# A change to a kernel

A Trainium2 kernel in Tile. Each change is traced through the code before it is run; then its result is given, and at the end why.

## The inputs

From the reference program:

~~~python
D_MODEL = 2048
BATCH = 1
SEQ = 256
DEPTH = 2
PLE_DIM = 256
NORM_EPS = 1e-6
ROPE_THETA = 10000.0
GDN_HEADS = 8
GDN_DK = 128
GDN_DV = 128
GDN_CONV = 4
GDN_CHUNK = 64
MLA_HEADS = 8
MLA_Q_RANK = 512
MLA_KV_RANK = 512
MLA_NOPE = 128
MLA_ROPE = 64
MLA_V = 128
MLA_BLOCK = 128
RET_HEADS = 8
RET_DK = D_MODEL // RET_HEADS
RET_DV = 2 * RET_DK
RET_CHUNK = 64
D_FF = 5632
FFN_CONV = 3
L0_SPLITS = (GDN_HEADS * GDN_DK, GDN_HEADS * GDN_DK, GDN_HEADS * GDN_DV, GDN_HEADS * GDN_DV,
             GDN_HEADS, GDN_HEADS, MLA_Q_RANK, MLA_KV_RANK, MLA_ROPE)
L0_IN = sum(L0_SPLITS)
L0_MIX = GDN_HEADS * GDN_DV + MLA_HEADS * MLA_V
L1_SPLITS = (RET_HEADS * RET_DK, RET_HEADS * RET_DK, RET_HEADS * RET_DV, RET_HEADS * RET_DV)
L1_IN = sum(L1_SPLITS)
L1_MIX = RET_HEADS * RET_DV
kernel_name = 'hybrid_gdn_mla_retnet_block'
~~~

The reference program's inputs, by name, type and shape:

~~~text
x: float32 [1, 256, 2048]
p: float32 [2, 1, 256, 256]
positions: int32 [1, 256]
l0_attn_norm: float32 [2048]
l0_w_in: float32 [2048, 5200]
l0_gdn_conv: float32 [4, 3072]
l0_gdn_A_log: float32 [8]
l0_gdn_dt_bias: float32 [8]
l0_gdn_norm: float32 [128]
l0_mla_q_norm: float32 [512]
l0_mla_w_uq: float32 [512, 1536]
l0_mla_kv_norm: float32 [512]
l0_mla_w_ukv: float32 [512, 2048]
l0_w_out: float32 [2048, 2048]
l0_ffn_norm: float32 [2048]
l0_ffn_w_up: float32 [2048, 11264]
l0_ffn_conv_w: float32 [3, 11264]
l0_ffn_conv_b: float32 [11264]
l0_ffn_w_down: float32 [5632, 2048]
l0_ple_proj: float32 [256, 2048]
l0_ple_gate_norm: float32 [2048]
l0_ple_gate: float32 [2048, 2048]
l1_attn_norm: float32 [2048]
l1_w_in: float32 [2048, 12288]
l1_ret_norm: float32 [4096]
l1_w_out: float32 [4096, 2048]
l1_ffn_norm: float32 [2048]
l1_ffn_w_up: float32 [2048, 11264]
l1_ffn_conv_w: float32 [3, 11264]
l1_ffn_conv_b: float32 [11264]
l1_ffn_w_down: float32 [5632, 2048]
l1_ple_proj: float32 [256, 2048]
l1_ple_gate_norm: float32 [2048]
l1_ple_gate: float32 [2048, 2048]
final_norm: float32 [2048]
~~~

## The kernel

This version passes the check below. Parts that the changes do not touch are left out, as marked.

~~~python
import math
from collections import deque
from functools import partial
from contextlib import ExitStack
from itertools import chain
import numpy as np
import concourse.bass as bass
import concourse.tile as tile
from concourse import mybir
from concourse._compat import with_exitstack
F32 = mybir.dt.float32
F32R = mybir.dt.float32r
I32 = mybir.dt.int32
AF = mybir.ActivationFunctionType
ALU = mybir.AluOpType
AX = mybir.AxisListType
PSUM = bass.MemoryType.PSUM
P = 128
T1B = 8
PIECE = 1024
GRAIN0 = 512
IDLE = (10, 4)
GRAIN = 1024
T2B = 27
XB = 18
RAWB = 4
WB = 4
PSA = 2
PSB = 4
UNIT = 3
LAG = 2
RET_SHARE = [(2, 7 / 6), (0, 1.0), (2, 1.0), (0, 1.0), (2, 1.0), (0, 1.0), (2, 1.0), (0, 0.25)]
RET_JOINT = 2
RATES = [1.7, 1.1, 1.1, 0.95, 2.8]
D = 2048
S = 256
NH = 2
KB = D // P
CG = 4
EPS = 1e-6
D_FF = 5632
NFT = D_FF // P
L0_IN = 5200
HEADS = 8
PLE = 256
NEG = -1e30
NORMS = ["l0_attn_norm", "l0_ffn_norm", "l0_ple_gate_norm", "l1_attn_norm", "l1_ffn_norm", "l1_ple_gate_norm"]
C_NORM = {n: 16 * i for i, n in enumerate(NORMS)}
C_QN = 96
C_KVN = 100
C_GN = 104
C_RN = 105
C_GC = 137
N_PAR0 = 233
N_FFN = 352
MATS = ["triu", "sl", "incl", "m8", "f8", "f16", "f32", "f64", "perm", "mc0", "mz", "mc"]
M_OFF = {n: P * i for i, n in enumerate(MATS)}
C_IRET = P * len(MATS)
C_IMLA = C_IRET + 1
C_SIGN = C_IRET + 2
C_TOP = C_IRET + 3
C_BOT = C_IRET + 4
N_CST = C_IRET + 5
def _pieces(value, bits, count):
    out = []
    rest = value
    for _ in range(count):
        if rest == 0.0:
            break
        e = math.floor(math.log2(abs(rest)))
        q = 2.0 ** (e - bits + 1)
        part = math.floor(rest / q) * q
        out.append(part)
        rest -= part
    return out
@with_exitstack
def trunk(ctx: ExitStack, tc: tile.TileContext, a: dict):
    nc = tc.nc
    out = a["out"]
    cp = ctx.enter_context(tc.tile_pool(name="cp", bufs=1))
    rawp = ctx.enter_context(tc.tile_pool(name="rawp", bufs=RAWB))
    wp = ctx.enter_context(tc.tile_pool(name="wp", bufs=WB))
    xp = ctx.enter_context(tc.tile_pool(name="xp", bufs=XB))
    tp = ctx.enter_context(tc.tile_pool(name="tp", bufs=T2B))
    sp = ctx.enter_context(tc.tile_pool(name="sp", bufs=12))
    psa = ctx.enter_context(tc.tile_pool(name="psa", bufs=PSA, space=PSUM))
    psb = ctx.enter_context(tc.tile_pool(name="psb", bufs=PSB, space=PSUM))
    V, A, G, T = nc.vector, nc.scalar, nc.gpsimd, nc.tensor
    cnt = [0]
    def nm(s):
        cnt[0] += 1
        return f"{s}_{cnt[0]}"
    def t2(shape=(P, 512), dt=F32):
        return tp.tile(list(shape), dt, tag="t2", name=nm("t2"))
    def t1(shape=(P, S), dt=F32):
        return tp.tile(list(shape), dt, tag="t1", name=nm("t1"), bufs=T1B)
    def small(n):
        return sp.tile([P, n], F32, tag="small", name=nm("small"))
    def pa():
        return psa.tile([P, 2, 512], F32, tag="pa", name=nm("pa"))
    def pb():
        return psb.tile([P, 512], F32, tag="pb", name=nm("pb"))
    def xtile():
        return xp.tile([P, 2, 2, S], F32R, tag="xg", name=nm("xg"))
    def v4(t):
        return t.rearrange("p (u d) -> p u d", u=4)
    def bcm(m, n):
        return m.unsqueeze(1).to_broadcast([P, n, m.shape[-1]])
    def bcs(s, n):
        return s.unsqueeze(2).to_broadcast([P, s.shape[-1], n])
    h = [[None] * CG for _ in range(NH)]
    def load_x(i, c, q=nc.sync):
        h[i][c] = t2()
        q.dma_start(h[i][c], a["x"][i * P : (i + 1) * P, c * 512 : (c + 1) * 512])
    slab = rawp.tile([P, 2048], F32, tag="raw", name="slab")
    cst = slab[:, :N_CST]
    iret = cp.tile([P, 1], F32, name="iret", tag="iret")
    par = cp.tile([P, N_PAR0], F32, name="par", tag="par")
    ident = cp.tile([P, P], F32, name="ident", tag="ident")
    nc.scalar.dma_start(ident, a["cst"][:, N_CST : N_CST + P])
    ones = cp.tile([P, P], F32, name="ones", tag="ones")
    G.memset(ones, 1.0)
    mhalf = cp.tile([P, 16], F32, name="mhalf", tag="mhalf")
    G.memset(mhalf, -0.5)
    M = {n: cst[:, o : o + P] for n, o in M_OFF.items()}
    def col(c):
        return par[:, c : c + 1]
    def rsqrt(dst, src, n):
        G.tensor_tensor(dst, src, mhalf[:, :n], op=ALU.pow)
# ... lines 130 to 133 left out
    def load(src, k, n, parts=1):
        raw = rawp.tile([P, k, n], F32, tag="raw", name=nm("raw"))
        rows = src.rearrange("(k p) n -> p k n", p=P)
        for q in range(0, k, k // parts):
            c = slice(q, q + k // parts)
            nc.sync.dma_start(raw[:, c], rows[:, c])
        return raw
    def split(src, k, n, views=None):
        raw = ahead.popleft() if ahead else load(src, k, n)
        return cut(raw, k, n, views)
    def cut(raw, k, n, views=None):
        his, los = [], []
        step = max(1, PIECE // n)
        for k0 in range(0, k, step):
            kp = min(step, k - k0)
            hi = wp.tile([P, kp, n], F32R, tag="hi", name=nm("hi"))
            lo = wp.tile([P, kp, n], F32R, tag="lo", name=nm("lo"))
# ... lines 151 to 159 left out
        return his, los
    def run(gen):
        try:
            while True:
                next(gen)
        except StopIteration as e:
            return e.value
    last_mm = [None]
    todo = deque()
    def behind(step):
        with tc.issue_after(last_mm[0].ins):
            return step()
    def later(*steps):
        todo.extend(steps)
    def stepwise(gen, n):
        def step():
            with tc.issue_after(last_cast[0].ins), tc.issue_after(last_diff[0].ins):
                next(gen, None)
        later(*[step] * n)
    def turn():
        if todo:
            behind(todo.popleft())
    def weave(main, filler, rate):
        owed = 0.0
        while True:
            owed += rate
            while owed >= 1.0:
                owed -= 1.0
                next(filler, None)
            if behind(lambda: next(main, main)) is main:
                break
        run(filler)
    def turns(*gens):
        gens = list(gens)
        while gens:
            for g in list(gens):
                try:
                    next(g)
                    yield
                except StopIteration:
                    gens.remove(g)
    def mm3(o, ops, first, last):
        for n, (l, r) in enumerate(ops):
            T.matmul(o, l[0], r[0], start=first and n == 0, stop=False)
            T.matmul(o, l[0], r[1], start=False, stop=False)
        for n, (l, r) in enumerate(ops):
            T.matmul(o, l[1], r[0], start=False, stop=last and n == len(ops) - 1)
    def xr(tiles, k):
        t = tiles[k // 2]
        return t[:, k % 2].rearrange("p s t -> p (s t)"), t[:, k % 2, 0]
    def xl(tiles, k, i):
        t = tiles[k // 2]
        return t[:, k % 2, 0, i * P : (i + 1) * P], t[:, k % 2, 1, i * P : (i + 1) * P]
    def gemm_b(w, c0, tiles):
        ps = pa()
        for c in range(2):
            hi, lo = split(w[c * 1024 : (c + 1) * 1024, c0 : c0 + 256], 8, 256)
            for j in range(2):
                for k in range(8):
                    x2, xh = xr(tiles, c * 8 + k)
                    wh = hi[k][:, j * P : (j + 1) * P]
                    first = c == 0 and k == 0
                    last_mm[0] = T.matmul(ps[:, j], wh, x2, start=first, stop=False)
                turn()
                yield
            for j in range(2):
                for k in range(8):
                    last_mm[0] = T.matmul(ps[:, j, :S], lo[k][:, j * P : (j + 1) * P], xr(tiles, c * 8 + k)[1], start=False, stop=c == 1 and k == 7)
            turn()
            yield
        return ps
    def joined(ps, r):
        u = t2((P, 2, S))
        A.copy(u, ps[:, :, S:])
        V.tensor_add(u, u, ps[:, :, :S])
        if r is not None:
            V.tensor_tensor(u, u, bcm(r, 2), op=ALU.mult)
        return u
    def gemm_a(w, r0, nkb, c0, n, tiles, ps=None, begin=True, end=True):
# ... lines 239 to 242 left out
        while k0 < nkb:
            nk = min(4, nkb - k0)
            hi, lo = split(w[r0 + k0 * P : r0 + (k0 + nk) * P, c0 : c0 + n], nk, n)
            for i in range(NH):
                for k in range(nk):
                    xh, xw = xl(tiles, k0 + k, i)
                    T.matmul(o[i], xh, hi[k], start=begin and k0 + k == 0, stop=False)
                    last_mm[0] = T.matmul(o[i], xw, hi[k], start=False, stop=False)
                turn()
                yield
            for i in range(NH):
                for k in range(nk):
                    last_mm[0] = T.matmul(o[i], xl(tiles, k0 + k, i)[0], lo[k], start=False, stop=end and k0 + k == nkb - 1)
            turn()
            yield
            k0 += nk
        return ps
    def gained(src, gain):
        tiles = []
        for k2 in range(2):
            t = xtile()
            ps = pb()
            for kk in range(2):
                k = k2 * 2 + kk
                for i in range(NH):
                    T.transpose(ps[:, kk * S + i * P : kk * S + (i + 1) * P], src[i][:, k * P : (k + 1) * P], ident)
            for kk in range(2):
                g = col(gain + k2 * 2 + kk)
                pk = ps[:, kk * S : (kk + 1) * S]
                A.activation(t[:, kk, 0], pk, AF.Copy, scale=g)
                V.scalar_tensor_tensor(t[:, kk, 1], pk, g, t[:, kk, 0].bitcast(F32), op0=ALU.mult, op1=ALU.subtract)
            tiles.append(t)
        return tiles
    def gained_apart(src, gain):
        tiles, whole = [], []
        for k2 in range(2):
            ps = pb()
            for kk in range(2):
                k = k2 * 2 + kk
                for i in range(NH):
                    T.transpose(ps[:, kk * S + i * P : kk * S + (i + 1) * P], src[i][:, k * P : (k + 1) * P], ident)
            y = t2((P, 2, S))
            for kk in range(2):
                A.activation(y[:, kk], ps[:, kk * S : (kk + 1) * S], AF.Copy, scale=col(gain + k2 * 2 + kk))
            tiles.append(xtile())
            put_split(tiles[-1], 0, 2, y)
            whole.append(y)
        return tiles, whole
    class Norm:
        def __init__(self, gain, forms=None, narrow=False):
            self.gain = gain
            self.forms = forms
            self.narrow = narrow
            self.tiles = []
            self.ssq = small(8)
            self.r = None
        def feed(self, c):
            src = [h[i][c] for i in range(NH)]
            if self.forms is not None and c < 2:
                tiles, whole = gained_apart(src, self.gain + c * 4)
                self.forms.add(*whole, narrow=self.narrow and c == 0)
            else:
                tiles = gained(src, self.gain + c * 4)
            self.tiles += tiles
            self.squares(c)
        def squares(self, c):
            for i in range(NH):
                A.activation(t2(), h[i][c], AF.Square, accum_out=self.ssq[:, i * 4 + c : i * 4 + c + 1])
        def finish(self):
            ms = small(2)
            V.tensor_reduce(ms, self.ssq.rearrange("p (i c) -> p i c", i=NH), axis=AX.X, op=ALU.add)
            V.tensor_scalar(ms, ms, 1.0 / D, EPS, op0=ALU.mult, op1=ALU.add)
            self.r = small(2)
            rsqrt(self.r, ms, 2)
        def diagonal(self):
            self.dg = t1((P, 2, P))
            V.tensor_tensor(self.dg, bcm(ident, 2), bcs(self.r, P), op=ALU.mult)
        def broadcast(self):
            ps = pb()
            T.matmul(ps[:, :S], ones, self.dg.rearrange("p a b -> p (a b)"), start=True, stop=True)
            self.bc = cp.tile([P, S], F32, name=nm("rbc"), tag="rbc")
            A.copy(self.bc, ps[:, :S])
        def close(self):
            later(self.finish, self.diagonal, self.broadcast)
    def proj_add(w, parts, cols, after=None):
        for c in cols:
            ps = pa()
            for n, (r0, tiles, nkb) in enumerate(parts):
                yield from gemm_a(w, r0, nkb, c * 512, 512, tiles, ps, n == 0, n == len(parts) - 1)
            for i in range(NH):
                V.tensor_add(h[i][c], h[i][c], ps[:, i])
            if after is not None:
                later(partial(after, c))
    class Forms:
        def __init__(self):
            self.hi = []
            self.lo = []
        def add(self, y0, y1, narrow=False):
            a11, a21, a12, a22 = y0[:, :, :P], y0[:, :, P:], y1[:, :, :P], y1[:, :, P:]
            f = [t2((P, 2, 2, P)) for _ in range(2)]
            s1, s2, s3, s4 = f[0][:, 0], f[0][:, 1], f[1][:, 0], f[1][:, 1]
            V.tensor_sub(s1, a22, a21)
            V.scalar_tensor_tensor(s2, s1, -1.0, a11, op0=ALU.mult, op1=ALU.subtract)
            V.tensor_sub(s3, a11, a21)
            V.scalar_tensor_tensor(s4, a12, -1.0, s2, op0=ALU.mult, op1=ALU.subtract)
            his, los = [], []
            for j in range(2):
                if narrow:
                    parts = [(f[j][:, n], t1((P, 2, P), F32R), t1((P, 2, P), F32R)) for n in range(2)]
                else:
                    parts = [(f[j], t2((P, 2, 2, P), F32R), t2((P, 2, 2, P), F32R))]
                for src, hi, lo in parts:
                    A.copy(hi, src)
                    V.tensor_sub(lo, src, hi.bitcast(F32))
                    his += [hi] if narrow else [hi[:, 0], hi[:, 1]]
                    los += [lo] if narrow else [lo[:, 0], lo[:, 1]]
            self.hi.append(his)
            self.lo.append(los)
        def left(self, n):
            def at(q, k):
                return self.hi[q][n][:, k], self.lo[q][n][:, k]
            return at
    class Quads:
        def __init__(self, w, r0, cols, total):
            self.blocks = [w[r0 : r0 + 8 * P, c0 : c0 + 512].rearrange("(q h k p) n -> q h p k n", q=2, h=2, k=2) for c0 in cols]
            self.total = total
        def put(self, dst, hh, e):
            for q in range(2):
                nc.sync.dma_start(dst[q], self.blocks[e][q, hh])
        def plus(self, hh, e):
            for q in range(2):
                G.dma_start(self.total[q], self.blocks[e][q, hh], accum_op=ALU.add)
        def begin(self):
            self.put(self.total, 0, 0)
        def fresh(self, hh, e):
            raw = rawp.tile([P, 4, 512], F32, tag="raw", name=nm("raw"))
            dst = [raw[:, 2 * q : 2 * q + 2] for q in range(2)]
            self.put(dst, hh, e)
            return dst
    class Sevens:
        def __init__(self, jobs):
            self.jobs = deque(jobs)
            self.total = [xtile().bitcast(F32).rearrange("p a b c -> p a (b c)") for _ in range(2)]
            self.following()
        def following(self):
            if self.jobs:
                self.quads = Quads(*self.jobs.popleft(), self.total)
                self.quads.begin()
    DRAIN = object()
    def beside(main, side, lag, share):
        n, owed = 0, 0.0
        while True:
            try:
                if next(main) is DRAIN:
                    run(side)
                    continue
            except StopIteration as e:
                return e.value
            n += 1
            if n % UNIT == 0 and n > lag * UNIT:
                owed += share
                while owed >= 1.0:
                    owed -= 1.0
                    for _ in range(UNIT):
                        next(side, None)
    def into_h(c):
        def put(i, e, src, minus=False):
            V.tensor_tensor(h[i][c + e], h[i][c + e], src, op=ALU.subtract if minus else ALU.add)
        return put
    def into_new(cells):
        def put(i, e, src, minus=False):
            if (i, e) in cells:
                V.tensor_tensor(cells[i, e], cells[i, e], src, op=ALU.subtract if minus else ALU.add)
            else:
                cells[i, e] = t2()
                A.activation(cells[i, e], src, AF.Copy, scale=-1.0 if minus else 1.0)
        return put
    def seven(sevens, tiles, forms, put):
        quads = sevens.quads
        run_t, fresh, plus = quads.total, quads.fresh, quads.plus
        def x(half, i):
            def at(q, k):
                return xl(tiles, 4 * q + 2 * half + k, i)
            return at
        def product(o, left, right, start):
            los = []
            for q in range(2):
                hi, lo = cut(right[q], 2, 512)
                los.append(lo)
                for k in range(2):
                    l = left(q, k)
                    T.matmul(o, l[0], hi[k], start=start and q + k == 0, stop=False, skip_group_check=True)
                    last_mm[0] = T.matmul(o, l[1], hi[k], start=False, stop=False, skip_group_check=True)
                turn()
                yield
            for q in range(2):
                for k in range(2):
                    last_mm[0] = T.matmul(o, left(q, k)[0], los[q][k], start=False, stop=q + k == 2, skip_group_check=True)
            turn()
            yield
        acc = pb()
        yield from product(acc, x(0, 0), run_t, True)
        put(0, 0, acc)
        plus(0, 1)
        one = pb()
        yield from product(one, x(1, 0), fresh(1, 0), True)
        put(0, 0, one)
        two = pb()
        yield from product(two, forms.left(0), run_t, True)
        put(1, 1, two, True)
        plus(1, 1)
        b22 = fresh(1, 1)
        yield from product(two, forms.left(3), b22, False)
        put(0, 1, two, True)
        t3 = fresh(0, 1)
        for q in range(2):
            V.tensor_add(t3[q], t3[q], b22[q])
        yield from product(acc, forms.left(1), run_t, False)
        put(0, 1, acc, True)
        plus(1, 0)
        yield from product(acc, forms.left(2), t3, False)
        put(1, 1, acc, True)
        yield from product(acc, x(1, 1), run_t, False)
        sevens.following()
        put(1, 0, acc)
    def put_split(t, k, n, src):
        A.copy(t[:, k : k + n, 0], src)
        V.tensor_sub(t[:, k : k + n, 1], src, t[:, k : k + n, 0].bitcast(F32))
    def rope_tables(inv, cos, sin, sign):
        return run(rope_steps(inv, cos, sin, sign))
    def rope_steps(inv, cos, sin, sign):
        big = 2.0 * math.pi * 4096.0
        magic = 1.5 * 2.0 ** 23
        ang = t1((P, S))
        m = t1((P, S))
        n = t1((P, S))
        def turns_of(dst, period):
            V.tensor_scalar(dst, ang, 1.0 / period, None, op0=ALU.mult)
            V.tensor_scalar(dst, dst, magic, None, op0=ALU.add)
            V.tensor_scalar(dst, dst, -magic, None, op0=ALU.add)
        def take(k, parts):
            for part in parts:
                V.scalar_tensor_tensor(ang, k, -part, ang, op0=ALU.mult, op1=ALU.add)
# ... lines 486 to 511 left out
    cos_t = cp.tile([P, S], F32, name="cos_t", tag="cos_t")
    sin_t = cp.tile([P, S], F32, name="sin_t", tag="sin_t")
    def idle(n):
        ps = pb()
        for _ in range(n):
            T.matmul(ps[:, :P], ones, ones, start=True, stop=True)
# ... lines 518 to 520 left out
    X = n0.tiles
# ... lines 522 to 550 left out
    def kept(o, n):
        return slab[:, N_CST + o : N_CST + o + n]
# ... lines 553 to 556 left out
    def r_copy(dst, src, i):
        A.activation(dst, src, AF.Copy, scale=n0.r[:, i : i + 1])
    posf = cp.tile([P, S], F32, name="posf", tag="posf")
    alog = cp.tile([P, HEADS], F32, name="alog", tag="alog")
    dtb = cp.tile([P, HEADS], F32, name="dtb", tag="dtb")
# ... lines 562 to 567 left out
        def hh(t):
            return t.rearrange("p h i -> p i h")
        def sm():
            return small(16).rearrange("p (i h) -> p i h", i=NH)
# ... lines 572 to 612 left out
    def low_rank(src):
        sq = small(2)
        for i in range(NH):
            A.activation(t2(), src[i], AF.Square, accum_out=sq[:, i : i + 1])
        V.tensor_scalar(sq, sq, 1.0 / 512, EPS, op0=ALU.mult, op1=ALU.add)
        rr = small(2)
        rsqrt(rr, sq, 2)
        for i in range(NH):
            V.tensor_scalar(src[i], src[i], rr[:, i : i + 1], None, op0=ALU.mult)
# ... lines 622 to 637 left out
        def taken(g3=g3, ps=ps):
            for i in range(NH):
                if g3 == 0:
                    r_copy(ab[:, i], ps[:, i, 0:16], i)
                    r_copy(cq[i][:, 0:352], ps[:, i, 16:368], i)
                elif g3 == 1:
                    r_copy(cq[i][:, 352:512], ps[:, i, 0:160], i)
                    r_copy(ckv[i][:, 0:208], ps[:, i, 160:368], i)
                else:
                    r_copy(ckv[i][:, 208:512], ps[:, i, 0:304], i)
                    r_copy(kr[:, i, 0:64], ps[:, i, 304:368], i)
                    r_copy(kr[:, i, 64:128], ps[:, i, 304:368], i)
# ... lines 650 to 653 left out
    def rope64(dst, src):
        ps = pb()
        T.matmul(ps[:, :S], M["perm"], src, start=True, stop=True)
        t = t1((P, S))
        V.tensor_mul(t, ps[:, :S], sin_t)
        V.tensor_mul(dst, src, cos_t)
        V.tensor_add(dst, dst, t)
    kp = [kept(0, S), cp.tile([P, S], F32, name="kp1", tag="kp1")]
    def make_kp():
        V.tensor_copy(iret, cst[:, C_IRET : C_IRET + 1])
        ps = pb()
        for i in range(NH):
            T.transpose(ps[:, i * P : (i + 1) * P], kr[:, i], ident)
        krT = t1((P, S))
        A.copy(krT, ps[:, :S])
        kro = t1((P, S))
        rope64(kro, krT)
        for j, c in ((0, C_TOP), (1, C_BOT)):
            V.tensor_scalar(kp[j], kro, cst[:, c : c + 1], None, op0=ALU.mult)
    triu_r = cp.tile([P, P], F32R, name="triu_r", tag="triu_r")
# ... lines 674 to 690 left out
    def units(f):
        ps = pb()
        for u in range(4):
            T.transpose(ps[:, u * P : (u + 1) * P], f[:, u // 2, (u % 2) * P : (u % 2 + 1) * P], ident)
        return ps
    def unT(t):
        ps = pb()
        for u in range(4):
            T.transpose(ps[:, u * P : (u + 1) * P], t[:, u], ident)
        return ps
    def mm4(l, r):
        ps = pb()
        for u in range(4):
            T.matmul(ps[:, u * P : (u + 1) * P], l[:, u], r[:, u], start=True, stop=True)
        return ps
    def mm2(l, r, fl=lambda j: j, fr=lambda j: j):
        ps = pb()
        for j in range(2):
            T.matmul(ps[:, j * P : (j + 1) * P], l[:, fl(j)], r[:, fr(j)], start=True, stop=True)
        return ps
    def first(j):
        return 2 * j
    def second(j):
        return 2 * j + 1
    def two(ps):
        return ps[:, : 2 * P].rearrange("p (j d) -> p j d", j=2)
    def unit_norm(f):
        ps = units(f)
        raw = t2((P, 4, P))
        A.copy(raw, v4(ps))
        sq = t2((P, 4, P))
        A.activation(sq, raw, AF.Square)
        ss = small(4)
        V.tensor_reduce(ss, sq, axis=AX.X, op=ALU.add)
        V.tensor_scalar(ss, ss, EPS, None, op0=ALU.add)
        rr = small(4)
        rsqrt(rr, ss, 4)
        return raw, rr
    class Pair:
        def __init__(self, hp):
            self.hp = hp
            self.us = slice(4 * hp, 4 * hp + 4)
        def sc(self, t):
            return t.rearrange("p h i -> p (h i)")[:, self.us]
        def masks(self):
# ... lines 736 to 745 left out
            E = self.E = t2((P, 4, P))
# ... lines 747 to 751 left out
        def solve(self):
# ... lines 753 to 788 left out
            for lev in (8, 16, 32, 64):
                F = t2((P, 4, P))
# ... lines 791 to 799 left out
                W = t2((P, 4, P))
# ... lines 801 to 876 left out
        def by_head(t, lo, hi):
            return t.rearrange("p k (j c) -> p k j c", j=2)[:, :, :, lo:hi]
# ... lines 879 to 882 left out
        hi, lo = split(a["l0_mla_w_uq"][:, 384 * hp : 384 * (hp + 1)], 4, 384, views)
        def high(o, ws, src):
            for k, w in enumerate(ws):
                T.matmul(o, w, xr(src, k)[0], start=k == 0, stop=False)
        def low(o, ws, src):
            for k, w in enumerate(ws):
                T.matmul(o[:, :S], w, xr(src, k)[1], start=False, stop=k == len(ws) - 1)
        def cols(t, j):
            return [t[k][:, j * P : (j + 1) * P] for k in range(4)]
# ... lines 892 to 904 left out
        hi, lo = split(a["l0_mla_w_ukv"][:, 512 * hp : 512 * (hp + 1)], 4, 512)
# ... lines 906 to 998 left out
    def ffn(l, nf, nxt, aside=None):
        pin = []
        w_up, w_dn = a[f"l{l}_ffn_w_up"], a[f"l{l}_ffn_w_down"]
        fp = cp.tile([P, N_FFN], F32, name=nm("fp"), tag="fp")
        nc.sync.dma_start(fp, a["par"][:, N_PAR0 + l * N_FFN : N_PAR0 + (l + 1) * N_FFN])
        Xf = nf.tiles
        def fc(c):
            return fp[:, c : c + 1]
        def conv(cb, j0):
            ps = yield from gemm_b(w_up, cb, Xf)
            u = joined(ps, nf.bc)
            y = t2((P, 2, S))
            for j in range(2):
                ct = j0 + j
                A.activation(y[:, j], u[:, j], AF.Identity, scale=fc(ct + 176), bias=fc(ct + 264))
                for lag in range(1, 3):
                    V.scalar_tensor_tensor(y[:, j, lag:], u[:, j, : S - lag], fc(ct + (2 - lag) * 88), y[:, j, lag:], op0=ALU.mult, op1=ALU.add)
            return y
        def up(g0, g1, tiles, forms):
            kept = []
            for jp in range(g0, g1, 2):
                tiles.append(xtile())
                yg = yield from conv(jp * P, jp)
                yu = yield from conv(D_FF + jp * P, NFT + jp)
                A.activation(yg, yg, AF.Silu)
                V.tensor_mul(yg, yg, yu)
                put_split(tiles[-1], 0, 2, yg)
                if forms is not None:
                    kept.append(yg)
                    if len(kept) == 2:
                        forms.add(*kept)
                        kept = []
        def plain(g0, g1, tiles, cols):
            for c in cols:
                ps = [pb() for _ in range(NH)]
                yield from gemm_a(w_dn, g0 * P, g1 - g0, c * 512, 512, tiles, ps)
                for i in range(NH):
                    V.tensor_add(h[i][c], h[i][c], ps[i])
        groups = [(g, min(g + 8, NFT)) for g in range(0, NFT, 8)]
        by_seven = {g0: [0, 2] if n < len(groups) - 2 else [0] for n, (g0, g1) in enumerate(groups[:-1])}
        sevens = []
        def down(g0, g1, tiles, forms):
            fast = chain(*[seven(sevens[0], tiles, forms, into_h(c)) for c in by_seven[g0]])
            rest = [c for c in range(CG) if c - c % 2 not in by_seven[g0]]
            slow = plain(g0, g1, tiles, rest)
# ... lines 1044 to 1053 left out
        for n, (g0, g1) in enumerate(groups):
            forms = Forms() if g1 < NFT else None
            cur = (g0, g1, [], forms)
            going = up(g0, g1, cur[2], forms)
            if prev is None:
                for _ in range(LAG * UNIT):
                    next(going)
                sevens.append(Sevens([(w_dn, g * P, (c * 512, c * 512 + 512)) for g, cols in by_seven.items() for c in cols]))
                run(going)
            else:
                side = down(*prev)
                share = sum(7 if c in by_seven[prev[0]] else 4 for c in range(0, CG, 2))
                beside(going, side, LAG, (share - (g1 == NFT)) / (2 * (g1 - g0) - LAG))
                run(side)
            if n == 1 and aside is not None:
                aside()
            if n == len(groups) - 2:
                pin.append(ple_input(l))
            prev = cur
        later(lambda: pin.append(ple_tiles(pin.pop())))
        run(proj_add(w_dn, [(prev[0] * P, prev[2], prev[1] - prev[0])], range(CG), nxt.feed))
        later(nxt.finish)
        return pin[0]
    def ple_input(l):
        pt = t2((P, NH, PLE))
        nc.scalar.dma_start(pt, a["p"][l].rearrange("(i p) d -> p i d", p=P))
        return pt
    def ple_tiles(pt):
        ps = pb()
        for k in range(2):
            for i in range(NH):
                T.transpose(ps[:, k * S + i * P : k * S + (i + 1) * P], pt[:, i, k * P : (k + 1) * P], ident)
        px = xtile()
        p3 = ps.rearrange("p (k t) -> p k t", k=2)
        put_split(px, 0, 2, p3)
        return px
    def ple_add(i, c, ps, psp, r):
        sg = t2()
        ins = A.activation(sg, ps, AF.Sigmoid, scale=r[:, i : i + 1])
        V.tensor_tensor(sg, psp, sg, op=ALU.mult)
        V.tensor_add(h[i][c], h[i][c], sg)
        return ins
    def ple(l, ng, nxt, px, pair, last=None):
        gate = a[f"l{l}_ple_gate"]
        cells = {}
        put = into_new(cells)
        side = seven(Sevens([(gate, 0, (pair * 512, pair * 512 + 512))]), ng.tiles[:4], ng.forms, put)
        def main():
            for c in range(CG - 1 if last is not None else CG):
                e = c - pair
                if e in (0, 1):
                    ps = yield from gemm_a(gate, 1024, 8, c * 512, 512, ng.tiles[4:])
                    for i in range(NH):
                        put(i, e, ps[:, i])
                else:
                    ps = yield from gemm_a(gate, 0, KB, c * 512, 512, ng.tiles)
                psp = [pb() for _ in range(NH)]
                yield from gemm_a(a[f"l{l}_ple_proj"], 0, 2, c * 512, 512, [px], psp)
                if e == 0:
                    yield DRAIN
                for i in range(NH):
                    ple_add(i, c, cells[i, e] if e in (0, 1) else ps[:, i], psp[i], ng.r)
                later(lambda: None, partial(nxt.feed, c))
        beside(main(), side, 4 if pair > 1 else 1, 1.0)
        if last is not None:
            last(CG - 1, ng, px)
        else:
            nxt.close()
    ng = Norm(C_NORM["l0_ple_gate_norm"], Forms(), True)
    cos_r = cp.tile([P, S], F32, name="cos_r", tag="cos_t")
    sin_r = cp.tile([P, S], F32, name="sin_r", tag="sin_t")
    px = ffn(0, n, ng, lambda: rope_tables(iret, cos_r, sin_r, None))
    n1 = Norm(C_NORM["l1_attn_norm"], Forms())
    ple(0, ng, n1, px, 2)
    def scaled_tables():
        V.tensor_mul(cos_r, cos_r, n1.bc)
        V.tensor_mul(sin_r, sin_r, n1.bc)
    later(scaled_tables)
    w1 = a["l1_w_in"]
    X1 = n1.tiles
    def ret_rope(c0):
        ps = yield from gemm_b(w1, c0, X1)
        u = joined(ps, None)
        t1 = t2((P, 2, S))
        V.tensor_tensor(t1, u, bcm(cos_r, 2), op=ALU.mult)
        V.tensor_tensor(u, u, bcm(sin_r, 2), op=ALU.mult)
        V.tensor_sub(t1[:, 0], t1[:, 0], u[:, 1])
        V.tensor_add(t1[:, 1], t1[:, 1], u[:, 0])
        return t1
    def ret_joint(i8, put):
        q = yield from ret_rope(256 * i8)
        if i8 == 0:
            start_sevens()
        k = yield from ret_rope(2048 + 256 * i8)
        dec = t2((P, 384))
        nc.scalar.dma_start(dec, a["decay"][:, 384 * i8 : 384 * (i8 + 1)])
        gv = gemm_a(w1, 1024, 8, 4096 + 512 * i8, 512, X1[4:])
        for _ in range(2):
            next(gv)
            yield
        ps = pb()
        for s, sl in ((0, slice(0, S)), (1, slice(S, 384))):
            for kk in range(2):
                T.matmul(ps[:, sl], k[:, kk, s * P : (s + 1) * P], q[:, kk, s * P :], start=kk == 0, stop=kk == 1)
        V.tensor_tensor(dec, ps[:, :384], dec, op=ALU.mult)
        pt = [t2((P, 384), F32R) for _ in range(2)]
        A.copy(pt[0], dec)
        V.tensor_sub(pt[1], dec, pt[0].bitcast(F32))
        for e in range(2):
            if e == 1:
                gv = gemm_a(w1, 1024, 8, 8192 + 512 * i8, 512, X1[4:])
            ps = yield from gv
            for i in range(NH):
                put(i, e, ps[:, i])
        return pt
    def ret_rest(i8, cells, pt):
        v, ys = [], []
        for i in range(NH):
            vh, vl = t2(dt=F32R), t2(dt=F32R)
            r = n1.r[:, i : i + 1]
            A.activation(vh, cells[i, 0], AF.Copy, scale=r)
            V.scalar_tensor_tensor(vl, cells[i, 0], r, vh.bitcast(F32), op0=ALU.mult, op1=ALU.subtract)
            v.append((vh, vl))
        def pl(c):
            return pt[0][:, c : c + P], pt[1][:, c : c + P]
        def attend():
            ps = [pb() for _ in range(NH)]
            mm3(ps[0], [(pl(0), v[0])], True, True)
            mm3(ps[1], [(pl(P), v[0]), (pl(S), v[1])], True, True)
            for i in range(NH):
                st = small(6)
                V.bn_stats(st, ps[i])
                mv = small(2)
                V.bn_aggr(mv, st)
                rs = small(2)
                V.tensor_scalar(rs[:, 0:1], mv[:, 1:2], EPS, None, op0=ALU.add)
                rsqrt(rs[:, 1:2], rs[:, 0:1], 1)
                y = t2()
                V.tensor_scalar(y, ps[i], mv[:, 0:1], rs[:, 1:2], op0=ALU.subtract, op1=ALU.mult)
                ys.append(y)
        def gate():
            for i in range(NH):
                t = cells[i, 1]
                A.activation(t, t, AF.Silu, scale=n1.r[:, i : i + 1])
                V.tensor_mul(ys[i], ys[i], t)
        return attend, lambda: None, gate, lambda: None, lambda: None, lambda: None, partial(ret_tiles, i8, ys)
    def ret_head(i8, tail):
        gq = ret_rope(256 * i8)
        later(lambda: None, *(tail[:1] if i8 % 2 else tail))
        q = yield from gq
        k = yield from ret_rope(2048 + 256 * i8)
        if i8 % 2:
            later(tail[1])
        dec = t2((P, 384))
        nc.scalar.dma_start(dec, a["decay"][:, 384 * i8 : 384 * (i8 + 1)])
        gv = gemm_a(w1, 0, KB, 4096 + 512 * i8, 512, X1)
        for _ in range(2):
            next(gv)
            yield
        ps = pb()
        for s, sl in ((0, slice(0, S)), (1, slice(S, 384))):
            for kk in range(2):
                T.matmul(ps[:, sl], k[:, kk, s * P : (s + 1) * P], q[:, kk, s * P :], start=kk == 0, stop=kk == 1)
        V.tensor_tensor(dec, ps[:, :384], dec, op=ALU.mult)
        pt = [t2((P, 384), F32R) for _ in range(2)]
        A.copy(pt[0], dec)
        V.tensor_sub(pt[1], dec, pt[0].bitcast(F32))
        ps = yield from gv
        v = []
        for i in range(NH):
            vh, vl = t2(dt=F32R), t2(dt=F32R)
            r = n1.r[:, i : i + 1]
            A.activation(vh, ps[:, i], AF.Copy, scale=r)
            V.scalar_tensor_tensor(vl, ps[:, i], r, vh.bitcast(F32), op0=ALU.mult, op1=ALU.subtract)
            v.append((vh, vl))
        gg = gemm_a(w1, 0, KB, 8192 + 512 * i8, 512, X1)
        for _ in range(2):
            next(gg)
            yield
        ps = [pb() for _ in range(NH)]
        def pl(c):
            return pt[0][:, c : c + P], pt[1][:, c : c + P]
        mm3(ps[0], [(pl(0), v[0])], True, True)
        mm3(ps[1], [(pl(P), v[0]), (pl(S), v[1])], True, True)
        ys = []
        for i in range(NH):
            st = small(6)
            V.bn_stats(st, ps[i])
            mv = small(2)
            V.bn_aggr(mv, st)
            rs = small(2)
            V.tensor_scalar(rs[:, 0:1], mv[:, 1:2], EPS, None, op0=ALU.add)
            rsqrt(rs[:, 1:2], rs[:, 0:1], 1)
            y = t2()
            V.tensor_scalar(y, ps[i], mv[:, 0:1], rs[:, 1:2], op0=ALU.subtract, op1=ALU.mult)
            ys.append(y)
        ps = yield from gg
        def gate():
            for i in range(NH):
                t = t2()
                A.activation(t, ps[:, i], AF.Silu, scale=n1.r[:, i : i + 1])
                V.tensor_mul(ys[i], ys[i], t)
        return gate, partial(ret_tiles, i8, ys)
    def ret_tiles(i8, ys):
        if i8 < 6:
            tiles, whole = gained_apart(ys, C_RN + 4 * i8)
            if i8 % 2 == 0:
                ret_f.append(Forms())
            ret_f[-1].add(*whole, narrow=i8 % 2 == 0)
        else:
            tiles = gained(ys, C_RN + 4 * i8)
        ret_x.extend(tiles)
    def ret_out(o, after=None):
        run(proj_add(a["l1_w_out"], [(1024 * o, ret_x[4 * o : 4 * o + 4], 8)], range(CG), after))
    nf1 = Norm(C_NORM["l1_ffn_norm"])
    ret_x = []
    ret_f = []
    sevens1 = []
    def start_sevens():
        jobs = [(w1, 0, (4096 + 512 * i, 8192 + 512 * i)) for i in range(RET_JOINT)]
        jobs += [(a["l1_w_out"], 1024 * o, (c, c + 512)) for o in range(3) for c in (0, 1024)]
        sevens1.append(Sevens(jobs))
    def ret_side(put):
        yield from seven(sevens1[0], X1[:4], n1.forms, put)
    def ret_sevens(o):
        for c in (0, 2):
            yield from seven(sevens1[0], ret_x[4 * o : 4 * o + 4], ret_f[o], into_h(c))
    tail = ()
    for i8 in range(HEADS):
        if i8 < RET_JOINT:
            cells = {}
            later(lambda: None, *tail)
            side = ret_side(into_new(cells))
            pt = beside(ret_joint(i8, into_new(cells)), side, *RET_SHARE[i8])
            run(side)
            tail = ret_rest(i8, cells, pt)
        else:
            if i8 in (2, 4, 6):
                side = ret_sevens(i8 // 2 - 1)
            tail = beside(ret_head(i8, tail), side, *RET_SHARE[i8])
    later(*tail)
    run(side)
    ret_out(3, nf1.feed)
    nf1.close()
    ng1 = Norm(C_NORM["l1_ple_gate_norm"], Forms(), True)
    px = ffn(1, nf1, ng1)
    nl = Norm(None)
    hf = {}
    before_last = small(2)
    def square(i, c):
        A.activation(t2(), h[i][c], AF.Square, accum_out=nl.ssq[:, i * 4 + c : i * 4 + c + 1])
    def weighted(c):
        fn = t2()
        nc.scalar.dma_start(fn, a["final_norm"][:, c * 512 : (c + 1) * 512].to_broadcast([P, 512]))
        return fn
    def scaled(c):
        fn = weighted(c)
        for i in range(NH):
            square(i, c)
            hf[i, c] = t2()
            V.tensor_mul(hf[i, c], h[i][c], fn)
        if c == CG - 2:
            V.tensor_reduce(before_last, nl.ssq.rearrange("p (i c) -> p i c", i=NH)[:, :, : CG - 1], axis=AX.X, op=ALU.add)
            V.tensor_scalar(before_last, before_last, 1.0 / D, EPS, op0=ALU.mult, op1=ALU.add)
    def store(q, i, c):
        q.dma_start(out[i * P : (i + 1) * P, c * 512 : (c + 1) * 512], hf[i, c])
    def halves(c, ng, px):
        fn = weighted(c)
        gate = a["l1_ple_gate"]
        psp = run(gemm_a(a["l1_ple_proj"], 0, 2, c * 512, 512, [px]))
        ps = [pb() for _ in range(NH)]
        parts = [split(gate[k0 * P : (k0 + 4) * P, c * 512 : (c + 1) * 512], 4, 512) for k0 in (0, 4)]
        every = slice(0, 512)
        def part(sp, k0, i, his, los, n=every):
            hi, lo = sp
            for k in range(4) if his else ():
                xh, xw = xl(ng.tiles, k0 + k, i)
                T.matmul(ps[i][:, n], xh, hi[k][:, n], start=k0 + k == 0, stop=False, skip_group_check=True)
                T.matmul(ps[i][:, n], xw, hi[k][:, n], start=False, stop=False, skip_group_check=True)
            for k in range(4) if los else ():
                T.matmul(ps[i][:, n], xl(ng.tiles, k0 + k, i)[0], lo[k][:, n], start=False, stop=k0 + k == KB - 1, skip_group_check=True)
        def total(i, n=every):
            sg = t2()
            first = A.activation(sg[:, n], ps[i][:, n], AF.Sigmoid, scale=ng.r[:, i : i + 1])
            V.tensor_tensor(sg[:, n], psp[:, i, n], sg[:, n], op=ALU.mult)
            last = V.tensor_add(h[i][c][:, n], h[i][c][:, n], sg[:, n])
            sq = small(1)
            A.activation(sg[:, n], h[i][c][:, n], AF.Square, accum_out=sq)
            return first, last, sq
        def plus_mean(base, sq):
            ms = small(1)
            V.tensor_scalar(ms, sq, 1.0 / D, base, op0=ALU.mult, op1=ALU.add)
            return ms
        def root(i, ms):
            rsqrt(ms, ms, 1)
            hf[i, c] = t2()
            return ms
        def by_vector(i, r, k):
            if k == c:
                V.scalar_tensor_tensor(hf[i, c], h[i][c], r, fn, op0=ALU.mult, op1=ALU.mult)
            else:
                V.tensor_scalar(hf[i, k], hf[i, k], r, None, op0=ALU.mult)
            store(nc.sync, i, k)
        def by_scalar(i, r, k):
            A.activation(hf[i, k], hf[i, k], AF.Copy, scale=r)
            store(nc.sync if (i, k) == (1, 0) else nc.scalar, i, k)
# ... lines 1360 to 1387 left out
    nl.feed = scaled
    ple(1, ng1, nl, px, 1, halves)
def _constants():
    i = np.arange(P)
    r, c = i[:, None], i[None, :]
    def block(b):
        return ((r // (2 * b) == c // (2 * b)) & (r // b % 2 == 1) & (c // b % 2 == 0))
# ... lines 1395 to 1429 left out
WEIGHTS = ["l0_w_in", "l0_mla_w_uq", "l0_mla_w_ukv", "l0_w_out", "l0_ffn_w_up", "l0_ffn_w_down", "l0_ple_proj",
           "l0_ple_gate", "l1_w_in", "l1_w_out", "l1_ffn_w_up", "l1_ffn_w_down", "l1_ple_proj", "l1_ple_gate"]
def _arrays(inputs):
    def arr(n):
        return np.asarray(inputs[n])
    def cols(v):
        return np.ascontiguousarray(v.reshape(-1, P).T)
    parts = [cols(arr(n)) for n in NORMS]
    parts += [cols(arr("l0_mla_q_norm")), cols(arr("l0_mla_kv_norm")), cols(arr("l0_gdn_norm")), cols(arr("l1_ret_norm"))]
    parts += [cols(arr("l0_gdn_conv"))]
    for l in range(2):
        parts += [cols(arr(f"l{l}_ffn_conv_w")), cols(arr(f"l{l}_ffn_conv_b"))]
    cst, dec = _constants()
    arrays = {
        "x": arr("x").reshape(S, D),
        "p": arr("p").reshape(2, S, PLE),
        "positions": arr("positions").reshape(1, S),
        "par": np.concatenate(parts, axis=1),
        "cst": cst,
        "decay": dec,
        "a_log": arr("l0_gdn_A_log").reshape(1, HEADS),
        "dt_bias": arr("l0_gdn_dt_bias").reshape(1, HEADS),
        "final_norm": arr("final_norm").reshape(1, D),
    }
    for n in WEIGHTS:
        arrays[n] = arr(n)
    return {n: np.ascontiguousarray(v) for n, v in arrays.items()}
def _build(arrays):
    import concourse.bacc as _bacc
    nc = _bacc.Bacc("TRN2", target_bir_lowering=False, num_devices=1)
    aps = {}
    feed = {}
    for n, v in arrays.items():
        feed[f"in_{n}_dram"] = v
        aps[n] = nc.dram_tensor(f"in_{n}_dram", v.shape, mybir.dt.from_np(v.dtype), kind="ExternalInput").ap()
    aps["out"] = nc.dram_tensor("out_0_dram", (S, D), F32, kind="ExternalOutput").ap()
    with tile.TileContext(nc) as tc:
        trunk(tc, aps)
    return nc, feed
def kernel(**inputs):
    from concourse.bass_utils import run_bass_kernel_spmd as _run
    nc, feed = _build(_arrays(inputs))
    r = _run(nc, [feed], core_ids=[0])
    return r.results[0]["out_0_dram"].reshape(1, S, D)
~~~

## The check

Each version is built for the chip and then run in the instruction-level simulator with its race detector on. The run must end, and the outputs must be finite and agree with the reference within bounds. A version can fail by a data race, a semaphore race, a deadlock, NaN or inf, wrong values, a read of memory that it has not written, or a refusal by the build. The simulator fills memory that was never written with NaN and refuses most reads of bytes that still belong to an earlier tile. Tile gives a tile its slot at its first write; tiles of one tag take their slots in the order in which the code first writes them, while other ready work may be reordered; a deadlock over slots is found when the kernel is built. The race detector takes semaphore waits and drains, with what follows from them, as order. Queue order serves between TensorE's matmuls and transposes, except in the row-tile case below; on another engine it does not order a compute instruction's write after an earlier compute instruction's read, whatever the distance. It also counts as data races, when nothing orders them, two engines on one PSUM bank and 32-partition quadrant, reads included; two matmuls from different row tiles of one tiling mode into one bank and quadrant; and two Pool instructions in which different Q7 cores both read or both write the same 16 partitions, the cores being counted from each operand's start partition. A wait on an engine's compute instruction covers its earlier compute instructions. Most reads of SBUF or PSUM bytes last written under another tensor's name are refused, padding included.

## Change 1, to the kernel above

~~~diff
--- before.py
+++ after.py
@@ -29,8 +29,8 @@
 PSB = 4
 UNIT = 3
 LAG = 2
-RET_SHARE = [(2, 7 / 6), (0, 1.0), (2, 1.0), (0, 1.0), (2, 1.0), (0, 1.0), (2, 1.0), (0, 0.25)]
-RET_JOINT = 2
+RET_SHARE = [(2, 7 / 6), (0, 1.0), (2, 1.5), (0, 1.0), (2, 1.5), (0, 1.0), (2, 1.0), (0, 0.25)]
+RET_JOINT = (0, 1, 3, 5)
 RATES = [1.7, 1.1, 1.1, 0.95, 2.8]
 D = 2048
 S = 256
@@ -289,7 +289,7 @@
             whole.append(y)
         return tiles, whole
     class Norm:
-        def __init__(self, gain, forms=None, narrow=False):
+        def __init__(self, gain, forms=None, narrow=None):
             self.gain = gain
             self.forms = forms
             self.narrow = narrow
@@ -300,7 +300,7 @@
             src = [h[i][c] for i in range(NH)]
             if self.forms is not None and c < 2:
                 tiles, whole = gained_apart(src, self.gain + c * 4)
-                self.forms.add(*whole, narrow=self.narrow and c == 0)
+                self.forms.add(*whole, narrow=c == self.narrow)
             else:
                 tiles = gained(src, self.gain + c * 4)
             self.tiles += tiles
@@ -315,7 +315,7 @@
             self.r = small(2)
             rsqrt(self.r, ms, 2)
         def diagonal(self):
-            self.dg = t1((P, 2, P))
+            self.dg = t2((P, 2, P))
             V.tensor_tensor(self.dg, bcm(ident, 2), bcs(self.r, P), op=ALU.mult)
         def broadcast(self):
             ps = pb()
@@ -389,8 +389,8 @@
                 self.quads = Quads(*self.jobs.popleft(), self.total)
                 self.quads.begin()
     DRAIN = object()
-    def beside(main, side, lag, share):
-        n, owed = 0, 0.0
+    def beside(main, side, lag, share, whole=False):
+        n, owed, given = 0, 0.0, 0
         while True:
             try:
                 if next(main) is DRAIN:
@@ -405,6 +405,9 @@
                     owed -= 1.0
                     for _ in range(UNIT):
                         next(side, None)
+                    given += 1
+                    if whole and given % 7 == 0:
+                        owed = 0.0
     def into_h(c):
         def put(i, e, src, minus=False):
             V.tensor_tensor(h[i][c + e], h[i][c + e], src, op=ALU.subtract if minus else ALU.add)
@@ -1114,16 +1117,16 @@
                 for i in range(NH):
                     ple_add(i, c, cells[i, e] if e in (0, 1) else ps[:, i], psp[i], ng.r)
                 later(lambda: None, partial(nxt.feed, c))
-        beside(main(), side, 4 if pair > 1 else 1, 1.0)
+        beside(main(), side, pair, 1.0)
         if last is not None:
             last(CG - 1, ng, px)
         else:
             nxt.close()
-    ng = Norm(C_NORM["l0_ple_gate_norm"], Forms(), True)
+    ng = Norm(C_NORM["l0_ple_gate_norm"], Forms(), 0)
     cos_r = cp.tile([P, S], F32, name="cos_r", tag="cos_t")
     sin_r = cp.tile([P, S], F32, name="sin_r", tag="sin_t")
     px = ffn(0, n, ng, lambda: rope_tables(iret, cos_r, sin_r, None))
-    n1 = Norm(C_NORM["l1_attn_norm"], Forms())
+    n1 = Norm(C_NORM["l1_attn_norm"], Forms(), 1)
     ple(0, ng, n1, px, 2)
     def scaled_tables():
         V.tensor_mul(cos_r, cos_r, n1.bc)
@@ -1259,7 +1262,7 @@
             tiles, whole = gained_apart(ys, C_RN + 4 * i8)
             if i8 % 2 == 0:
                 ret_f.append(Forms())
-            ret_f[-1].add(*whole, narrow=i8 % 2 == 0)
+            ret_f[-1].add(*whole)
         else:
             tiles = gained(ys, C_RN + 4 * i8)
         ret_x.extend(tiles)
@@ -1270,8 +1273,12 @@
     ret_f = []
     sevens1 = []
     def start_sevens():
-        jobs = [(w1, 0, (4096 + 512 * i, 8192 + 512 * i)) for i in range(RET_JOINT)]
-        jobs += [(a["l1_w_out"], 1024 * o, (c, c + 512)) for o in range(3) for c in (0, 1024)]
+        jobs = []
+        for i in range(HEADS):
+            if i in RET_JOINT:
+                jobs.append((w1, 0, (4096 + 512 * i, 8192 + 512 * i)))
+            if i in (2, 4, 6):
+                jobs += [(a["l1_w_out"], 512 * (i - 2), (c, c + 512)) for c in (0, 1024)]
         sevens1.append(Sevens(jobs))
     def ret_side(put):
         yield from seven(sevens1[0], X1[:4], n1.forms, put)
@@ -1280,22 +1287,24 @@
             yield from seven(sevens1[0], ret_x[4 * o : 4 * o + 4], ret_f[o], into_h(c))
     tail = ()
     for i8 in range(HEADS):
-        if i8 < RET_JOINT:
+        if i8 in RET_JOINT:
             cells = {}
+            side = ret_side(into_new(cells))
             later(lambda: None, *tail)
-            side = ret_side(into_new(cells))
             pt = beside(ret_joint(i8, into_new(cells)), side, *RET_SHARE[i8])
             run(side)
             tail = ret_rest(i8, cells, pt)
         else:
             if i8 in (2, 4, 6):
                 side = ret_sevens(i8 // 2 - 1)
-            tail = beside(ret_head(i8, tail), side, *RET_SHARE[i8])
+            tail = beside(ret_head(i8, tail), side, *RET_SHARE[i8], whole=True)
+            if i8 in (2, 4):
+                run(side)
     later(*tail)
     run(side)
     ret_out(3, nf1.feed)
     nf1.close()
-    ng1 = Norm(C_NORM["l1_ple_gate_norm"], Forms(), True)
+    ng1 = Norm(C_NORM["l1_ple_gate_norm"], Forms(), 0)
     px = ffn(1, nf1, ng1)
     nl = Norm(None)
     hf = {}
~~~

### Trace

1. Hunks in order.
 - Constants: `RET_SHARE` at 2 and 4 goes from 1.0 to 1.5; `RET_JOINT` becomes the tuple (0, 1, 3, 5).
 - `Norm.__init__` and `feed`: `narrow` is now the index of the narrow group, which uses tag t1.
 - `diagonal`: `dg` moves from tag t1 to tag t2, shape (P, 2, P).
 - `beside`: a `given` counter, and with `whole`, `owed` cleared after each 7 units.
 - `ple`: lag 4 becomes 2 for pair 2; pair 1 keeps 1.
 - Norm constructions: ng and ng1 narrow at 0, n1 narrow at 1.
 - `ret_tiles`: forms always wide (t2).
 - `start_sevens`: interleaved job order.
 - Head loop: membership test, generator made before `later`, `whole=True`, `run(side)` at 2 and 4.

2. Does the job queue match its consumers? Jobs: w1 for 0, w1 for 1, w_out rows 512*(2-2)=0 twice, w1 for 3, w_out rows 1024 twice, w1 for 5, w_out rows 2048 twice. Consumers: joint 0, joint 1, `ret_sevens(0)` (two sevens), joint 3, `ret_sevens(1)`, joint 5, `ret_sevens(2)`. `seven` reads `sevens.quads` at its first next, and `sevens.following()` is in its trailing code. That code must run before the next side begins. After head 2 and head 4 `run(side)` finishes it, and after joints the existing `run(side)` does. Orders and rows agree.

3. Are the side's inputs made before it starts in heads 2, 4, 6? The preceding joint's tail has 7 entries; with the leading lambda there are 8. `gemm_b` takes one turn per yield. With lag 2, the side starts at n = 9 (`n % UNIT == 0 and n > 6`), after 9 turns. `ret_tiles` is turn 8, so `ret_x[4*o:4*o+4]` and `ret_f[o]` q=1 exist. The entry at q=0 came from the even head, in joint 3's or 5's turn 3 (lambda, gate, ret_tiles). Closed by `if n % UNIT == 0 and n > lag * UNIT`.

4. Tail shapes: joints call `later(lambda: None, *tail)`, which takes any length. The only odd plain head is 7, whose tail comes from head 6, a pair; `tail[:1]` and `tail[1]` fit. Head 2's gate reads the pa tile of gg; in joint 3 it runs at turn 2, before k's `pa()` after the sixth yield. psa has 2 slots: gg's and q's. No third is asked for early.

5. Pacing in head 2: main has 2+2+4+4 = 12 units. Units 3 to 12 give 1,2,1,2,1 = 7, clear, then 1,2,1,2,1 = 7. All 14 products are issued in the head, and the trailing code in `run(side)`. Head 6 gives ten at share 1.0, head 7 three, the rest afterwards. A cleared `owed` only delays work; no step is lost, since `run(side)` drains.

6. t1, 8 slots. `n1.forms` at c=1 takes 2 x 2 x 2 = 8 tiles and keeps them until joint 5. At that first write, does ng.forms still hold them? In `ple(0)` columns 0 and 1 cost 5 units each (4 gate chunks, 1 proj). With lag 2 the side's product k falls at main unit 2+k, so product 6, the last user of forms (`forms.left(2)`), is at unit 8. `nxt.feed(1)` is queued after unit 10. The old tiles' last readers stand earlier on the tensor queue, so the wait ends.

7. Does anything else ask for t1 while all 8 are held? `diagonal` now uses t2, `ret_tiles` is wide, and in `ret_rope` the name `t1` is a local `t2((P, 2, S))`. `nf1.close` uses the t2 diagonal. ng1.feed(0) comes long after joint 5. `rope_tables` runs in ffn(0), before ng's feeds. No requester remains in the held span.

8. t2, 27 slots, is the tight one. Held: h 8, n1.forms c=0 4 (two hi, two lo). Joint 1: the tail brings pt 2, v 4, gate cells 2, total 20; attend at turn 2 adds 2 y and releases 6. `ret_tiles(0)` adds whole 2, f 2, forms 4: at most 22. Base afterwards is 16. At the scores: q, k, dec, pt 2 and up to 4 cells give 25. At the end pt 2 and cells 4 give 22; `ret_rest` rises to about 25 while cells[i,0] are released.

9. Head 2 starts at 16 + 8 = 24. Attend's two y give 26 even before pt and v are released; then 20, and 18 after the gate. q brings 19. `ret_tiles(1)`: whole 2 (21), ys go (19), f 2 (21), whole go, hi and lo pairs, ending at 8+4+8+q = 21. k: 21 + 2 = 23, then 22. dec 23, pt up to 25; q, k, dec released: 22. v takes 4: 26. Do the two ys of this head make 28? The `mm3` calls precede the y writes, and v and pt have no later readers, so both are free without y: 20 + 2 = 22. Side uses `into_h`, no t2 cells. Peak 26 under 27.

10. Middle and last trips: ret_f[0]'s 8 are free before joint 3, so joint 3 starts at 8+4+2 = 14 and returns to base 16; head 4 repeats head 2. In joint 5 n1.forms are freed at the end; head 6 starts at 20, and heads 6 and 7 hold 8+8 plus ys 2, q, k, u: about 22. `ple(0)`: h 8, ng.forms wide 4, cells 4, n1 wide 4, transients 4 or so: about 24.

11. xp, 18 slots: X1 8, total 2, ret_x 4 for the active o plus 2 or fewer: 16. The last pair makes 18 at worst, with X1's readers already issued. The o=2 schedule is the same ten plus three units.

12. PSUM psb, 4 slots: the side holds acc and `two`. The plain head's attend takes 2, making 4. Joint tails run attend at turn 2, before the side's first product at n = 3 in joint 1; in heads 2, 4 and 6 before n = 9. `two` has the readers of `one` traced before it, and the next seven's `acc` those of `acc` and `two`.

13. Operands: narrow hi and lo at index q=1 are [P, 2, P], and `left` reads `self.hi[q][n][:, k]`, list order j, n both ways. dg in a t2 tile is written by V over all 256 columns and read at the same shape by `T.matmul`. `c == self.narrow` with None is False. Joint 3 and 5 use gemm rows 1024 up with `X1[4:]` and seven rows 0 to 1023 with `X1[:4]`; columns 4096+512*i8 and 8192+512*i8 match.

14. The left-out lines: the early norms' `dg` now takes a t2 slot, and that count cannot be formed from printed lines. Values: two more heads use the seven-product form, whose rounding the check already bears elsewhere.

15. Weighing: no race, stale read or shape fault was found. The riskiest new demand is t2 in heads 2 and 4, reaching 26 of 27, closed by the `mm3` calls standing before `y = t2()`. The residual risk is a slot deadlock in lines left out. The forecast is that the version passes.

Verdict before the run: it passes the check (chance of passing: 84 in 100).

### Result

The version passed the check. It also gave the right result on a Trainium2 chip.

## Why change 1 passed

A near version deadlocked:

~~~text
DeadlockException: Deadlock detected!
Tile t1_2214_12412 (needed by I-12413, InstTensorTensor from kernel.py::319) is waiting for a slot of tag 't1' of pool 'tp' (bufs=8); all of that tag's slots are held by t1_2148_12106, t1_2149_12107, t1_2150_12108, t1_2151_12109, t1_2152_12114, t1_2153_12115, t1_2154_12116, t1_2155_12117.
Tile hi_2249_12603 (needed by I-12605, InstTensorCopy from kernel.py::156) is waiting for a slot of tag 'hi' of pool 'wp' (bufs=4); all of that tag's slots are held by hi_2228_12500, hi_2230_12508, hi_2240_12570, hi_2242_12578.
[cut]
~~~

From that version to this one:

~~~diff
--- before.py
+++ after.py
@@ -316,5 +316,5 @@
             rsqrt(self.r, ms, 2)
         def diagonal(self):
-            self.dg = t1((P, 2, P))
+            self.dg = t2((P, 2, P))
             V.tensor_tensor(self.dg, bcm(ident, 2), bcs(self.r, P), op=ALU.mult)
         def broadcast(self):
~~~

The easiest place to break is tag t1 of pool `tp`, with 8 slots. `Norm(C_NORM["l1_attn_norm"], Forms(), 1)` makes `n1.feed(1)` write narrow forms: 2 values of j × 2 parts × (hi, lo) = 8 t1 tiles. Products of joints 0, 1, 3 and 5 read them, so they stay held until joint 5. At the end of `ple(0, ...)`, `nxt.close()` queues `diagonal`, and joint 0 needs its result through `n1.bc` and `scaled_tables`. With `self.dg = t2((P, 2, P))` that tile asks for no t1 slot, and the cycle is absent.

The near version differs only there. Its message names an `InstTensorTensor` at `kernel.py::319`, which is the `V.tensor_tensor(self.dg, ...)` line, waiting for t1 while eight tiles, t1_2148 to t1_2155, hold every slot. Those eight are likely n1's narrow forms, since the message does not say who wrote them. The waiting `hi` tile is likely a follower.

In the kernel before the change n1 had wide forms in t2. ng's narrow tiles were last read by product 6 of `ple`'s side, traced before `n1.close`. The deciding rule, that a first write needs a free slot of its tag, comes from the check and the message.

The trace in hindsight. The forecast was right. Steps 6 and 7 decided it: step 6 counts the 8 narrow tiles against 8 slots, and step 7 notes that "`diagonal` now uses t2". Step 15 ranks t2 as the riskiest demand, while the near run broke on t1, a risk step 7 had closed.

Step 3 is false in "came from the even head, in joint 3's or 5's turn 3" for head 2: there the q=0 entry comes from joint 0's tail, at turn 8 of joint 1, which is still early enough.

The counts in steps 5, 8 and 9 recount correctly: 7 + 7 products in head 2, and 26 of 27 t2 slots. Step 14 rested on left-out lines; the pass settles that the early norms' t2 slot fits.

To carry over. When a change makes long-lived tiles fill every slot of a tag, list each later first write under that tag, small helpers like `diagonal` included, and check whether the holders' last readers depend on it.
